# A change to a kernel

A Trainium2 kernel in raw Bass. Each change is traced through the code before it is run; then its result is given, and at the end why.

## The inputs

From the reference program:

~~~python
D_MODEL = 1024
BATCH = 1
SEQ = 512
DEPTH = 2
GROUP_WIDTH = 256
MIX_WIDTH = 4 * GROUP_WIDTH
NORM_EPS = 1e-6
SSM_HEADS = 4
SSM_HEAD_DIM = 64
SSM_GROUPS = 2
SSM_STATE = 64
SSM_CONV = 4
SSM_CHUNK = 128
SSM_XBC = SSM_HEADS * SSM_HEAD_DIM + 2 * SSM_GROUPS * SSM_STATE
SSM_IN = GROUP_WIDTH + SSM_XBC + SSM_HEADS
LRU_BLOCKS = 4
LRU_BLOCK_DIM = 64
LRU_CONV = 4
LRU_C = 8.0
LRU_IN = 2 * GROUP_WIDTH
RWKV_HEADS = 4
RWKV_HEAD_DIM = 64
RWKV_DECAY_LORA = 64
RWKV_ICLR_LORA = 64
RWKV_GATE_LORA = 128
RWKV_GN_EPS = 64e-5
RWKV_IN = 3 * GROUP_WIDTH + RWKV_DECAY_LORA + RWKV_ICLR_LORA + RWKV_GATE_LORA
NSA_HEADS = 4
NSA_HEAD_DIM = 64
NSA_CMP_STRIDE = 16
NSA_CMP_LEN = 2 * NSA_CMP_STRIDE
NSA_CMP_HIDDEN = 256
NSA_SEL_BLOCK = 64
NSA_SEL_TOPN = 16
NSA_WINDOW = 512
NSA_Q_BLOCK = 128
NSA_FORCE = 1e4
NSA_IN = NSA_HEADS * NSA_HEAD_DIM + 6 * NSA_HEAD_DIM + 3 * NSA_HEADS
N_IN = SSM_IN + LRU_IN + RWKV_IN + NSA_IN
PEER_HEADS = 8
PEER_NKEYS = 128
PEER_KEY_DIM = 128
~~~

The reference program's inputs, by name, type and shape:

~~~text
x: float32 [1, 512, 1024]
mix_norm: float32 [2, 1024]
w_in: float32 [2, 1024, 2960]
w_out: float32 [2, 1024, 1024]
ssm_conv_w: float32 [2, 4, 512]
ssm_conv_b: float32 [2, 512]
ssm_dt_bias: float32 [2, 4]
ssm_a_log: float32 [2, 4]
ssm_d: float32 [2, 4]
ssm_norm: float32 [2, 256]
lru_conv_w: float32 [2, 4, 256]
lru_conv_b: float32 [2, 256]
lru_wa: float32 [2, 4, 64, 64]
lru_ba: float32 [2, 4, 64]
lru_wi: float32 [2, 4, 64, 64]
lru_bi: float32 [2, 4, 64]
lru_lambda: float32 [2, 256]
rwkv_mu: float32 [2, 1024]
rwkv_w0: float32 [2, 256]
rwkv_w2: float32 [2, 64, 256]
rwkv_a0: float32 [2, 256]
rwkv_a2: float32 [2, 64, 256]
rwkv_g2: float32 [2, 128, 256]
rwkv_kk: float32 [2, 256]
rwkv_ka: float32 [2, 256]
rwkv_rk: float32 [2, 4, 64]
rwkv_ln_w: float32 [2, 256]
rwkv_ln_b: float32 [2, 256]
nsa_cmp_pos: float32 [2, 2, 32, 64]
nsa_cmp_w1: float32 [2, 2, 2048, 256]
nsa_cmp_w2: float32 [2, 2, 256, 64]
ffn_norm: float32 [2, 1024]
peer_wq: float32 [2, 1024, 2048]
peer_keys: float32 [2, 8, 2, 128, 128]
peer_u: float32 [2, 16384, 1024]
peer_v: float32 [2, 16384, 1024]
final_norm: float32 [1024]
~~~

## The kernel

This version passes the check below. Parts that the changes do not touch are left out, as marked.

~~~python
import math
from contextlib import ExitStack, contextmanager
import numpy as np
import concourse.bass as bass
from concourse import mybir
F32 = mybir.dt.float32
F32R = mybir.dt.float32r
U32 = mybir.dt.uint32
ALU = mybir.AluOpType
ACT = mybir.ActivationFunctionType
AX = mybir.AxisListType
P = 128
SEQ = 512
# ... lines 14 to 22 left out
T_Q, T_CMP, T_KSKW, T_VSVW = 19, 21, 22, 23
# ... lines 24 to 28 left out
    at = 0
# ... lines 30 to 40 left out
def stage(nc, *names):
    with ExitStack() as held:
        sems = {n: held.enter_context(nc.semaphore(n)) for n in names}
        with nc.Block() as block:
            yield block, sems
        engines = (nc.sync, nc.scalar, nc.vector, nc.tensor, nc.gpsimd)
        for n, s in enumerate(sems.values()):
            engines[n % len(engines)].sem_clear(s)
        nc.all_engine_barrier()
def in_order(engine, done):
    count = [0]
    def step(instruction):
        count[0] += 1
        instruction.then_inc(done, 1)
        engine.wait_ge(done, count[0])
    return step
def make_constants(nc, k, x):
    with stage(nc, "const_done", "x_in") as (block, s):
# ... lines 59 to 63 left out
        def _(pool):
            step = in_order(pool, s["const_done"])
            step(nc.gpsimd.memset(k.ones[:, :], 1.0))
            def keep(out, src, pattern, base, mult, op=ALU.is_ge, fill=0.0):
                step(nc.gpsimd.affine_select(out=out, in_=src, compare_op=op, fill=fill, base=base,
# ... lines 69 to 86 left out
def norm_and_transpose(nc, k, gain, hi, lo, weights, layer_tile, beside, late=None):
    ON_DVE = (2, 4, 6)
    with stage(nc, "weights_in", "beside_in", "zeroed", "squares", "dve_squares", "variance", "deviation", "inverse", "scaled", "turned",
               "hi_done", "late_act", "late_dve", "lo_done") as (block, s):
        @block.sync
        def _(sp):
            for dst, src in beside:
                sp.dma_start(dst, src).then_inc(s["beside_in"], 16)
# ... lines 95 to 98 left out
        if late is None:
            @block.gpsimd
            def _(pool):
                nc.gpsimd.memset(k.cols[:, :, 0:LEAD], 0.0).then_inc(s["zeroed"], 1)
# ... lines 103 to 119 left out
        def _(dve):
# ... lines 121 to 132 left out
            for b in range(DB):
# ... lines 134 to 136 left out
                nc.vector.scalar_tensor_tensor(out=lo[:, b, :], in0=k.bank[b][:, :], scalar=k.vec[:, gain + b:gain + b + 1],
                                               in1=hi[:, b, :].bitcast(F32), op0=ALU.mult, op1=ALU.subtract).then_inc(s["lo_done"], 1)
# ... lines 139 to 149 left out
def three_products(nc, out, left, right, first, last):
    nc.tensor.matmul(out, left[0], right[0], start=first, stop=False)
    nc.tensor.matmul(out, left[0], right[1], start=False, stop=False)
    return nc.tensor.matmul(out, left[1], right[0], start=False, stop=last)
def project(nc, k, weights, layer_tile, n_tiles, out, lead, x_hi, x_lo, beside=None):
    per = SLOTS
    trips = n_tiles // per
    with ExitStack() as held:
        w_hi = held.enter_context(nc.sbuf_tensor(f"w_hi{n_tiles}", [P, 2, DM], F32R))
        w_lo = held.enter_context(nc.sbuf_tensor(f"w_lo{n_tiles}", [P, 2, DM], F32R))
        with stage(nc, "tile_done", "act_out", "dve_out", "hi_done", "lo_done", *[f"weights_in{u}" for u in range(per)],
# ... lines 161 to 171 left out
            def _(sp):
                for u in range(per):
                    sp.sem_inc(loaded[u], 16)
# ... lines 175 to 180 left out
            def _(pe):
                def trip(it, last_trip):
                    for u in range(per):
                        pe.wait_ge(s["lo_done"], it * per + (u + 1))
                        pe.wait_ge(s["dve_out"] if u % 2 else s["act_out"], it * (per // 2) + (u // 2 + 1))
                        for b in range(DB):
                            c = slice(b * P, (b + 1) * P)
# ... lines 188 to 200 left out
            def place(it, u):
                at = it * per + u
                at = slice(at, at + 1) if isinstance(it, int) else bass.ds(at, 1)
                return out[:, at, lead:lead + SEQ].rearrange("p a t -> p (a t)")
            @block.scalar
            def _(act):
                def hi(it, u):
                    act.wait_ge(loaded[u % per], it * 16 + 16 * (u // per + 1))
                    nc.scalar.copy(w_hi[:, u % 2, :], k.ring[:, u % per, :]).then_inc(s["hi_done"], 1)
                act.sem_inc(s["act_out"], per // 2)
                hi(0, 0)
                hi(0, 1)
                def trip(it, last_trip):
                    for u in range(per):
# ... lines 215 to 217 left out
                        if u % 2 == 0:
                            nc.scalar.copy(place(it, u), k.bank[u][:, :]).then_inc(s["act_out"], 1)
# ... lines 220 to 223 left out
            def _(dve):
                def low(it, u):
                    dve.wait_ge(s["hi_done"], it * per + (u + 1))
                    nc.vector.tensor_tensor(w_lo[:, u % 2, :], k.ring[:, u % per, :], w_hi[:, u % 2, :].bitcast(F32),
                                            ALU.subtract).then_inc(s["lo_done"], 1)
                dve.sem_inc(s["dve_out"], per // 2)
# ... lines 230 to 241 left out
def lay_out(a):
    L = DEPTH
# ... lines 244 to 260 left out
    rows = lambda v: np.broadcast_to(v[:, None, :], (L, P, v.shape[1]))
    vecs = np.concatenate([
# ... lines 263 to 268 left out
        rows(a["ssm_dt_bias"]), rows(a["ssm_a_log"]),
# ... lines 270 to 288 left out
def conv(nc, k, step, out, tile, weight, bias):
    src = k.cols[:, tile, :]
    step(nc.vector.tensor_scalar(out, src[:, LEAD - 3:LEAD - 3 + SEQ], k.vec[:, weight:weight + 1],
                                 k.vec[:, bias:bias + 1], ALU.mult, ALU.add))
    for tap in range(1, 4):
        step(nc.vector.scalar_tensor_tensor(out=out, in0=src[:, LEAD - 3 + tap:LEAD - 3 + tap + SEQ],
# ... lines 295 to 307 left out
def ssd_mixer(nc, k, xbc, sz):
    H = SSD_HEADS
    with ExitStack() as held:
        def sb(name, shape):
            return held.enter_context(nc.sbuf_tensor(name, shape, F32))
        c_pad = sb("ssd_c_pad", [P, 2, SEQ])
        decay = k.wide[:, 2:4, :].rearrange("p a c -> p (a c)").rearrange("p (t h l) -> p t h l", t=TT, h=H)
        row_decay = k.xT[:, 0:4, :].rearrange("p t (h l) -> p t h l", h=H)
        scores = k.xT[:, 4:8, :].rearrange("p t (h l) -> p t h l", h=H)
# ... lines 317 to 326 left out
        with stage(nc, "dve_done",
                   "sums", "cs_out", "diffs", "exps", "row_exps", "turned", "xdt_ready", "c_ready", "gram",
# ... lines 329 to 331 left out
            def _(act):
# ... lines 333 to 337 left out
                nc.scalar.activation(to_end[:, :], to_end[:, :], ACT.Exp).then_inc(s["exps"], 1)
                act.wait_ge(s["diffs"], 2)
                nc.scalar.activation(decay, decay, ACT.Exp).then_inc(s["exps"], 1)
                for g in range(2):
                    act.wait_ge(s["gated"], g + 1)
                    nc.scalar.activation(k.xT[:, g, :], y[:, g, :], ACT.Square).then_inc(s["squared"], 1)
# ... lines 344 to 346 left out
            def _(dve):
                step = in_order(dve, s["dve_done"])
# ... lines 349 to 354 left out
                for t in range(TT):
                    dve.wait_ge(s["row_exps"], t + 1)
                    last = nc.vector.tensor_tensor(v4(to_end)[:, t, :],
                                                   k.bank[t][:, :].rearrange("p (h l) -> p h l", h=H)[:, :, P - 1],
                                                   v4(cs)[:, t, :], ALU.subtract)
                last.then_inc(s["diffs"], 1)
                for t in range(TT):
                    for h in range(H):
                        last = nc.vector.tensor_scalar(decay[:, t, h, :], k.bank[t][:, h * P:(h + 1) * P],
                                                       cs[:, t * H + h:t * H + h + 1], 0.0, ALU.subtract, ALU.min)
# ... lines 365 to 381 left out
                dve.wait_ge(s["exps"], 1)
# ... lines 383 to 386 left out
                dve.wait_ge(s["exps"], 2)
# ... lines 388 to 423 left out
            def _(pe):
                nc.tensor.matmul(k.bank[4][:, 0:TT * H], k.upper[:, :], da[:, :], start=True, stop=True).then_inc(s["sums"], 1)
# ... lines 426 to 459 left out
                for g in range(2):
                    pe.wait_ge(s["squared"], g + 1)
                    for t in range(TT):
                        last = nc.tensor.matmul(k.bank[0][:, g * TT + t:g * TT + t + 1], k.xT[:, g, t * P:(t + 1) * P], k.ones[:, 0:1],
# ... lines 464 to 472 left out
class MixersBeside:
# ... lines 474 to 479 left out
    def __init__(self, nc, k, held, xbc, silu_z):
        def sb(name, shape):
            return held.enter_context(nc.sbuf_tensor(name, shape, F32))
# ... lines 483 to 485 left out
        self.nc, self.k, self.step = nc, k, None
        self.xr, self.rate, self.gate_i, self.a = (k.wide[:, n, :].rearrange("p (i t) -> p i t", t=SEQ) for n in range(4))
        self.th, self.den, self.gel, self.scan = (k.xT[:, 2 * n:2 * n + 2, :] for n in range(4))
# ... lines 489 to 507 left out
    def scalar(self, act, s, tile):
# ... lines 509 to 512 left out
        if tile in (12, 13):
            i = tile - 12
            act.wait_ge(s["gates_sum"], i + 1)
            for n, (dst, b) in enumerate(((self.rate, "lru_ba"), (self.gate_i, "lru_bi"))):
# ... lines 517 to 539 left out
    def vector(self, dve, s, tile):
# ... lines 541 to 543 left out
        step, x_pad, xr, gate_i, den = self.step, self.x_pad, self.xr, self.gate_i, self.den
# ... lines 545 to 552 left out
        if tile == 7:
            for i in range(2):
                step(nc.vector.tensor_copy(x_pad[0:64, i, 0, :], xr[0:64, i, :]))
                step(nc.vector.tensor_copy(x_pad[64:128, i, 1, :], xr[64:128, i, :]))
                dve.sem_inc(s["x_ready"], 1)
        if tile in self.CONV_AFTER:
# ... lines 559 to 562 left out
            dve.sem_inc(s["conv_done"], 1)
# ... lines 564 to 612 left out
            step(nc.vector.tensor_tensor(k.mixed[:, 2:4, :], self.scan, self.gel, ALU.mult))
DECAY = math.exp(-0.5)
CH = 32
NCH = SEQ // CH
def rwkv_prepare(nc, k, r):
    pair = lambda ap: ap.rearrange("p i t -> p (i t)")
    mix = r.mix
    slot = lambda i: k.cols[:, i:i + 2, LEAD:LEAD + SEQ]
    vec = lambda name, i: k.vec[:, VEC[name] + i:VEC[name] + i + 1]
    shifted = k.cols[:, T_R:T_R + 8, LEAD - 1:LEAD - 1 + SEQ]
    now = k.cols[:, T_R:T_R + 8, LEAD:LEAD + SEQ]
    diff = k.cols[:, 0:8, LEAD:LEAD + SEQ]
    sig_w, a, bonus, g = k.xT[:, 6:8, :], k.xT[:, 2:4, :], k.xT[:, 0:2, :], k.xT[:, 4:6, :]
# ... lines 626 to 637 stand in the diff
            nc.scalar.activation(r.lpad[0:64, 0, :], mix[0:64, 6, :], ACT.Tanh).then_inc(s["lora_in"], 1)
            nc.scalar.activation(mix[:, 7, :], mix[:, 7, :], ACT.Sigmoid).then_inc(s["lora_in"], 1)
            for i in range(2):
                act.wait_ge(s["lora_out"], 3 * i + 1)
                nc.scalar.activation(sig_w[:, i, :], k.bank[i][:, :], ACT.Sigmoid, bias=vec("w0", i)).then_inc(s["gates"], 1)
                act.wait_ge(s["lora_out"], 3 * i + 2)
                nc.scalar.activation(a[:, i, :], k.bank[2 + i][:, :], ACT.Sigmoid, bias=vec("a0", i)).then_inc(s["gates"], 1)
            act.wait_ge(s["mixed_in"], 1)
            for i in range(2):
                nc.scalar.activation(kk[:, i, :], mix[:, 2 + i, :], ACT.Copy, scale=vec("kk", i)).then_inc(s["kk_ready"], 1)
            act.wait_ge(s["kk_ready"], 2)
            nc.scalar.activation(tmp, kk, ACT.Square).then_inc(s["kk_sq"], 1)
            act.wait_ge(s["lora_out"], 6)
            for i in range(2):
                nc.scalar.copy(g[:, i, :], k.bank[4 + i][:, :]).then_inc(s["gates"], 1)
            act.wait_ge(s["scanned"], 1)
            nc.scalar.activation(pdec, total, ACT.Exp, scale=-DECAY).then_inc(s["exps"], 1)
            nc.scalar.activation(inv, total, ACT.Exp, scale=DECAY).then_inc(s["exps"], 1)
# ... lines 656 to 668 stand in the diff
            def mixed(i):
                step(nc.vector.scalar_tensor_tensor(out=mix[:, i, :], in0=diff[:, i, :], scalar=vec("mu", i),
                                                    in1=now[:, i, :], op0=ALU.mult, op1=ALU.add))
            def low_rank_inputs():
                mixed(6)
                mixed(7)
                dve.wait_ge(s["zeroed"], 1)
                nc.vector.tensor_copy(r.lpad[64:128, 1, :], mix[64:128, 6, :]).then_inc(s["padded"], 1)
                dve.wait_ge(s["padded"], 1)
            for tiles in (slice(6, 8), slice(0, 6)):
                step(nc.vector.tensor_tensor(diff[:, tiles, :], shifted[:, tiles, :], now[:, tiles, :], ALU.subtract))
                if tiles.start == 6:
                    low_rank_inputs()
            for i in (2, 3, 0, 1, 4, 5):
                mixed(i)
                if i == 3:
                    dve.sem_inc(s["mixed_in"], 1)
            dve.wait_ge(s["kk_sum"], 1)
            nc.vector.tensor_scalar(k.dt[:, :], k.bank[6][:, 0:4 * TT], 1e-30, None, ALU.max).then_inc(s["kk_var"], 1)
# ... lines 688 to 691 left out
            nc.vector.tensor_tensor(prev, total, sig_w, ALU.subtract).then_inc(s["scanned"], 1)
            step(nc.vector.tensor_scalar(k.stat[:, 16:18], k.vec[:, VEC["ka"]:VEC["ka"] + 2], -1.0, 1.0, ALU.mult, ALU.add))
            for i in range(2):
                step(nc.vector.tensor_scalar(bonus[:, i, :], a[:, i, :], vec("ka", i), k.stat[:, 16 + i:17 + i], ALU.mult, ALU.add))
            dve.wait_ge(s["kk_dev"], 1)
            step(nc.vector.tensor_scalar(k.dt[:, :], k.dt[:, :], 1e-12, None, ALU.max))
            nc.vector.reciprocal(k.dt[:, :], k.dt[:, :]).then_inc(s["kk_inv"], 1)
            step(nc.vector.tensor_tensor(mix[:, 2:4, :], mix[:, 2:4, :], bonus, ALU.mult))
            for i in range(2):
                dve.wait_ge(s["kk_wide"], i + 1)
                step(nc.vector.tensor_tensor(kk[:, i, :], kk[:, i, :], k.bank[6 + i][:, :], ALU.mult))
            for i in range(2):
                nc.vector.scalar_tensor_tensor(out=tmp[:, i, :], in0=mix[:, i, :], scalar=vec("rk", i),
                                               in1=mix[:, 2 + i, :], op0=ALU.mult, op1=ALU.mult).then_inc(s["rk_ready"], 1)
# ... lines 706 to 717 stand in the diff
                dve.wait_ge(s["rk_sum"], i + 1)
                step(nc.vector.tensor_tensor(bonus[:, i, :], k.bank[i][:, :], mix[:, 4 + i, :], ALU.mult))
        @block.tensor
        def _(pe):
            pe.wait_ge(s["lora_in"], 2)
            for i in range(2):
                for n, rhs in ((0, r.lpad[:, 0, :]), (1, r.lpad[:, 1, :]), (2, mix[:, 7, :])):
                    w = k.lora[:, (n // 2) * 256 + i * P:(n // 2) * 256 + (i + 1) * P]
                    nc.tensor.matmul(k.bank[2 * n + i][:, :], w, rhs, start=True, stop=True).then_inc(s["lora_out"], 1)
            pe.wait_ge(s["kk_sq"], 1)
            for i in range(2):
                for t in range(TT):
# ... lines 730 to 733 left out
            pe.wait_ge(s["kk_inv"], 1)
            for i in range(2):
# ... lines 736 to 740 left out
                last.then_inc(s["kk_wide"], 1)
            pe.wait_ge(s["rk_ready"], 2)
            for i in range(2):
                nc.tensor.matmul(k.bank[i][:, :], k.same[64][:, :], tmp[:, i, :], start=True, stop=True).then_inc(s["rk_sum"], 1)
def rwkv_chunks(nc, k, r):
    N, NT, A16, A32, B, C, D, N2, N2T, INT, IN2 = m = [r.m[:, i, :, :] for i in range(11)]
    IN4, XT, T, Q, W, T2, Q2, Q3 = m[8], m[0], m[7], m[1], m[9], m[10], m[8], m[7]
    of_pair = lambda i: slice(2 * i, 2 * i + 2)
    mid = lambda i: (k.bank[3 * i], k.bank[3 * i + 1], k.bank[3 * i + 2], k.bank[6 + i])
    two = lambda bank, at: bank[:, at:at + 256].rearrange("p (h t) -> p h t", h=2)
    bc = lambda mask: mask.unsqueeze(1).to_broadcast([P, 2, P])
    ident2 = bc(k.ident[:, :])
    PE_STEPS = ("gram", "n2", "n4", "tq", "bv", "w", "tq2", "w2", "q3", "ut", "ta", "local")
    DVE_STEPS = ("n", "int", "n2", "a_d", "in4", "b_c", "t", "tq2", "q3", "rg", "h")
    ACT_STEPS = ("turn", "n2t", "xt", "q", "bv", "w", "w2", "u", "y")
    POOL_STEPS = ("beta_v", "u")
    def after(engine, sem, steps, name, t):
        engine.wait_ge(sem, t * len(steps) + steps.index(name) + 1)
    with stage(nc, "zeroed", "dve_done", "act_done",
               *[f"{name}{i}" for i in range(2) for name in ("turned", "product", "dve_kept", "act_kept", "pool_kept")]) as (block, s):
        pe_did = lambda e, i, name, t: after(e, s[f"product{i}"], PE_STEPS, name, t)
        dve_did = lambda e, i, name, t: after(e, s[f"dve_kept{i}"], DVE_STEPS, name, t)
        act_did = lambda e, i, name, t: after(e, s[f"act_kept{i}"], ACT_STEPS, name, t)
        pool_did = lambda e, i, name, t: after(e, s[f"pool_kept{i}"], POOL_STEPS, name, t)
        pairs = range(2)
        @block.tensor
        def _(pe):
            mm = nc.tensor.matmul
            def turn(i, t):
                c = slice(t * P, (t + 1) * P)
# ... lines 771 to 776 stand in the diff
            for i in pairs:
# ... lines 778 to 791 stand in the diff
                    act_did(pe, i, "turn", t)
                    for h, o, q in of_heads(i):
                        mm(X[:, o], NT[:, h, :], N[:, h, :], start=True, stop=True)
                        last = mm(V[:, o], N[:, h, :], NT[:, h, :], start=True, stop=True)
                    last.then_inc(s[f"product{i}"], 1)
                for i in pairs:
                    X, Y, Z, V = mid(i)
                    dve_did(pe, i, "n2", t)
                    act_did(pe, i, "n2t", t)
                    for h, o, q in of_heads(i):
                        mm(X[:, o], N2T[:, h, :], N2[:, h, :], start=True, stop=True)
                        last = mm(V[:, o], IN2[:, h, :], INT[:, h, :], start=True, stop=True)
                    last.then_inc(s[f"product{i}"], 1)
                for i in pairs:
                    X, Y, Z, V = mid(i)
                    dve_did(pe, i, "in4", t)
                    act_did(pe, i, "xt", t)
                    for h, o, q in of_heads(i):
                        mm(Y[:, o], XT[:, h, :], IN4[:, h, :], start=True, stop=True)
                        last = mm(X[:, o], IN4[:, h, :], XT[:, h, :], start=True, stop=True)
                    last.then_inc(s[f"product{i}"], 1)
                for i in pairs:
                    X, Y, Z, V = mid(i)
                    dve_did(pe, i, "b_c", t)
                    for h, o, q in of_heads(i):
                        last = mm(V[:, q], B[:, h, :], r.vT[:, h, :], start=True, stop=True)
                    last.then_inc(s[f"product{i}"], 1)
                for i in pairs:
                    X, Y, Z, V = mid(i)
                    dve_did(pe, i, "t", t)
                    for h, o, q in of_heads(i):
                        last = mm(Z[:, o], A16[:, h, :], T[:, h, :], start=True, stop=True)
                    last.then_inc(s[f"product{i}"], 1)
                for i in pairs:
                    X, Y, Z, V = mid(i)
                    act_did(pe, i, "w", t)
                    for h, o, q in of_heads(i):
                        mm(Y[:, o], Q[:, h, :], W[:, h, :], start=True, stop=True)
                        last = mm(X[:, o], W[:, h, :], Q[:, h, :], start=True, stop=True)
                    last.then_inc(s[f"product{i}"], 1)
                for i in pairs:
                    X, Y, Z, V = mid(i)
                    dve_did(pe, i, "tq2", t)
                    for h, o, q in of_heads(i):
                        last = mm(Z[:, o], A32[:, h, :], T2[:, h, :], start=True, stop=True)
                    last.then_inc(s[f"product{i}"], 1)
                for i in pairs:
                    X, Y, Z, V = mid(i)
                    act_did(pe, i, "w2", t)
                    for h, o, q in of_heads(i):
                        last = mm(V[:, o], W[:, h, :], Q2[:, h, :], start=True, stop=True)
                    last.then_inc(s[f"product{i}"], 1)
                for i in pairs:
                    X, Y, Z, V = mid(i)
                    dve_did(pe, i, "q3", t)
                    act_did(pe, i, "bv", t)
                    for h, o, q in of_heads(i):
                        last = mm(Z[:, o], Q3[:, h, :], r.bva[:, h, :], start=True, stop=True)
                    last.then_inc(s[f"product{i}"], 1)
                    if t < TT - 1:
                        turn(i, t + 1)
                for i in pairs:
                    X, Y, Z, V = mid(i)
                    act_did(pe, i, "u", t)
                    pool_did(pe, i, "beta_v", t)
                    for h, o, q in of_heads(i):
                        mm(Y[q, 0:P], r.taT[:, h, :], D[:, h, :], start=True, stop=True)
                        mm(Y[q, P:3 * P], r.taT[:, h, :], r.beta_c[:, h, :, :].rearrange("p c d -> p (c d)"), start=True, stop=True)
                        mm(Z[q, 0:P], r.vT[:, h, :], C[:, h, :], start=True, stop=False)
                        last = mm(Z[q, 0:P], r.uT[:, h, :], D[:, h, :], start=False, stop=True)
                    last.then_inc(s[f"product{i}"], 1)
                for i in pairs:
                    X, Y, Z, V = mid(i)
                    pool_did(pe, i, "u", t)
                    for h, o, q in of_heads(i):
                        mm(X[q, 0:256], r.kapT[:, h, :], r.v_c[:, h, :, :].rearrange("p c d -> p (c d)"), start=True, stop=False)
                        last = mm(X[q, 0:256], r.betT[:, h, :], r.u_c[:, h, :, :].rearrange("p c d -> p (c d)"), start=False, stop=True)
                    last.then_inc(s[f"product{i}"], 1)
        @block.vector
        def _(dve):
            step = in_order(dve, s["dve_done"])
# ... lines 873 to 875 left out
            step(nc.vector.tensor_tensor(mk[:, 2, :], k.same[16][:, :], k.same[8][:, :], ALU.subtract))
            step(nc.vector.tensor_tensor(mk[:, 2, :], mk[:, 2, :], k.strict[:, :], ALU.mult))
            step(nc.vector.tensor_tensor(mk[:, 3, :], k.same[32][:, :], k.same[16][:, :], ALU.subtract))
# ... lines 879 to 881 left out
            tt = nc.vector.tensor_tensor
            for t in range(TT):
                c = slice(t * P, (t + 1) * P)
                for i in pairs:
                    X, Y, Z, V = mid(i)
                    hh = of_pair(i)
                    pe_did(dve, i, "gram", t)
                    step(tt(N[:, hh, :], two(X, 0), bc(mk[:, 0, :]), ALU.mult))
                    tt(NT[:, hh, :], two(Y, 0), bc(mk[:, 1, :]), ALU.mult).then_inc(s[f"dve_kept{i}"], 1)
                    dve_did(dve, i, "n", t)
                    tt(INT[:, hh, :], NT[:, hh, :], ident2, ALU.add).then_inc(s[f"dve_kept{i}"], 1)
                for i in pairs:
                    X, Y, Z, V = mid(i)
# ... lines 895 to 897 left out
                    tt(IN2[:, hh, :], two(X, 0), ident2, ALU.add).then_inc(s[f"dve_kept{i}"], 1)
                    tt(A16[:, hh, :], two(Y, 0), bc(mk[:, 2, :]), ALU.mult)
                    tt(A32[:, hh, :], two(Y, 0), bc(mk[:, 3, :]), ALU.mult)
                    tt(D[:, hh, :], two(Y, 256), bc(mk[:, 5, :]), ALU.mult).then_inc(s[f"dve_kept{i}"], 1)
                for i in pairs:
                    X, Y, Z, V = mid(i)
                    hh = of_pair(i)
                    pe_did(dve, i, "n4", t)
                    tt(IN4[:, hh, :], two(X, 0), ident2, ALU.add).then_inc(s[f"dve_kept{i}"], 1)
                    tt(B[:, hh, :], two(Z, 0), bc(mk[:, 4, :]), ALU.mult)
                    tt(C[:, hh, :], two(Z, 256), bc(mk[:, 5, :]), ALU.mult).then_inc(s[f"dve_kept{i}"], 1)
                for i in pairs:
                    X, Y, Z, V = mid(i)
                    pe_did(dve, i, "tq", t)
                    nc.vector.tensor_copy(T[:, of_pair(i), :], two(Y, 0)).then_inc(s[f"dve_kept{i}"], 1)
                for i in pairs:
                    X, Y, Z, V = mid(i)
                    hh = of_pair(i)
                    act_did(dve, i, "q", t)
                    pe_did(dve, i, "tq2", t)
                    step(tt(T2[:, hh, :], T[:, hh, :], two(Y, 0), ALU.subtract))
                    tt(Q2[:, hh, :], Q[:, hh, :], two(X, 0), ALU.subtract).then_inc(s[f"dve_kept{i}"], 1)
                for i in pairs:
                    X, Y, Z, V = mid(i)
                    hh = of_pair(i)
                    pe_did(dve, i, "q3", t)
                    dve_did(dve, i, "tq2", t)
                    tt(Q3[:, hh, :], Q2[:, hh, :], two(V, 0), ALU.subtract).then_inc(s[f"dve_kept{i}"], 1)
                if t == 0:
                    dve.wait_ge(s["zeroed"], 1)
# ... lines 928 to 934 stand in the diff
                        last = tt(r.G(i, t)[q, :, q], k.ident[q, q].unsqueeze(1).to_broadcast([64, 4, 64]), gp[q, :, :], ALU.subtract)
                    last.then_inc(s[f"dve_kept{i}"], 1)
                for i in pairs:
                    X, Y, Z, V = mid(i)
                    pe_did(dve, i, "local", t)
                    hp = X[:, 0:256].rearrange("p (c v) -> p c v", c=4)
                    for e in range(2):
                        q = slice(64 * e, 64 * e + 64)
                        last = tt(r.H(i, t)[q, :, q], hp[q, :, :], r.p_end[q, i, 4 * t:4 * t + 4].unsqueeze(2).to_broadcast([64, 4, 64]), ALU.mult)
                    last.then_inc(s[f"dve_kept{i}"], 1)
        @block.scalar
        def _(act):
            step = in_order(act, s["act_done"])
            cp = nc.scalar.copy
            heads = lambda bank, at: bank[:, at:at + P].rearrange("p (h d) -> p h d", h=2)
            for t in range(TT):
                c = slice(t * P, (t + 1) * P)
                for i in pairs:
                    X, Y, Z, V = mid(i)
# ... lines 954 to 957 left out
                    step(cp(r.bva[:, hh, 64:128], heads(V, 0)))
                    step(cp(r.betT[:, hh, :], heads(V, P)))
                    step(cp(r.kapT[:, hh, :], heads(V, 2 * P)))
                    cp(r.vT[:, hh, :], heads(V, 3 * P)).then_inc(s[f"act_kept{i}"], 1)
                for name, after_step, dst, at in (("n2t", "n2", N2T, 3), ("xt", "n4", XT, 3), ("q", "tq", Q, 0)):
                    for i in pairs:
                        pe_did(act, i, after_step, t)
                        cp(dst[:, of_pair(i), :], two(mid(i)[at], 0)).then_inc(s[f"act_kept{i}"], 1)
                for i in pairs:
                    pe_did(act, i, "bv", t)
                    cp(r.bva[:, of_pair(i), 0:64], heads(mid(i)[3], 0)).then_inc(s[f"act_kept{i}"], 1)
                for after_step in ("w", "w2"):
                    for i in pairs:
                        pe_did(act, i, after_step, t)
                        cp(W[:, of_pair(i), :], two(mid(i)[2], 0)).then_inc(s[f"act_kept{i}"], 1)
                for i in pairs:
                    hh, Z = of_pair(i), mid(i)[2]
                    pe_did(act, i, "ut", t)
                    step(nc.scalar.activation(r.uT[:, hh, :], two(Z, 0)[:, :, 0:64], ACT.Copy, scale=-1.0))
                    cp(r.taT[:, hh, :], two(Z, 0)[:, :, 64:128]).then_inc(s[f"act_kept{i}"], 1)
                for i in pairs:
                    pe_did(act, i, "ta", t)
                    cp(k.mixed[:, 4 + i, c], mid(i)[2][:, 0:P]).then_inc(s[f"act_kept{i}"], 1)
        @block.gpsimd
        def _(pool):
            rows = k.same[32][:, :].rearrange("p (c w) -> p c w", w=CH)[:, :, 0]
            def spread(dst, src, i):
                for h in range(2 * i, 2 * i + 2):
                    last = nc.gpsimd.tensor_tensor(dst[:, h, :, :], src[:, h, :].unsqueeze(1).to_broadcast([P, 4, 64]),
                                                   rows.unsqueeze(2).to_broadcast([P, 4, 64]), ALU.mult)
                return last
            nc.gpsimd.memset(k.cols[:, 0:16, LEAD:LEAD + SEQ], 0.0).then_inc(s["zeroed"], 1)
            for t in range(TT):
                for i in pairs:
                    act_did(pool, i, "turn", t)
                    spread(r.beta_c, r.betT, i)
                    spread(r.v_c, r.vT, i).then_inc(s[f"pool_kept{i}"], 1)
                for i in pairs:
                    act_did(pool, i, "u", t)
                    spread(r.u_c, r.uT, i).then_inc(s[f"pool_kept{i}"], 1)
def rwkv_mixer(nc, k, r):
    with ExitStack() as held:
# ... lines 1000 to 1010 stand in the diff
            rwkv_prepare(nc, k, r)
        r.m = sb("rw_m", [P, 11, 4, P])
        r.bva = sb("rw_bva", [P, 4, P])
        r.betT = sb("rw_betT", [P, 4, 64])
        r.kapT = sb("rw_kapT", [P, 4, 64])
        r.vT = sb("rw_vT", [P, 4, 64])
        r.uT = sb("rw_uT", [P, 4, 64])
        r.taT = sb("rw_taT", [P, 4, 64])
        r.beta_c = sb("rw_beta_c", [P, 4, 4, 64])
        r.v_c = sb("rw_v_c", [P, 4, 4, 64])
        r.u_c = sb("rw_u_c", [P, 4, 4, 64])
        rwkv_chunks(nc, k, r)
NBLK = 32
def attention(nc, k, a):
# ... lines 1025 to 1030 left out
    S, X, PT = 3, 3, 2
    with stage(nc, "dve_done", "pool_done", "bias_ready", "moved", "keys_ready", "values_turned", "values_ready",
               "gate_ready", "scores", "read", "biased", "exps", "inverse", "scaled", "turned", "kept", "summed", "w1_in",
# ... lines 1034 to 1043 left out
        def _(pool):
# ... lines 1045 to 1052 left out
            for u, (qt, h, br) in enumerate(units):
# ... lines 1054 to 1058 left out
        def _(dve):
            step = in_order(dve, s["dve_done"])
# ... lines 1061 to 1068 left out
            for u, (qt, h, br) in enumerate(units):
# ... lines 1070 to 1079 left out
                if u >= 1:
                    dve.wait_ge(s["exps"], u)
# ... lines 1082 to 1084 left out
                elif u in gather:
                    v, half = gather[u]
                    q, at = slice(64 * v, 64 * v + 64), LEAD + 16 * half
                    src = k.cols[q, T_CMP, at:at + 31 * 16].rearrange("p (n j) -> p j n", j=16)
                    pos = k.vec[q, VEC["pos"] + 16 * half:VEC["pos"] + 16 * half + 16].unsqueeze(2).to_broadcast([64, 16, 31])
                    nc.vector.tensor_tensor(a.blocks[q, v, 16 * half:16 * half + 16, 0:31], src, pos, ALU.add).then_inc(s["blocks_ready"], 1)
            dve.wait_ge(s["exps"], n)
# ... lines 1092 to 1096 left out
        def _(act):
            nc.scalar.activation(a.gate[:, :, :], k.smallT[:, :, 4:16], ACT.Sigmoid).then_inc(s["gate_ready"], 1)
            for i in range(n + 2):
                if i < n:
                    act.wait_ge(s["biased"], i + 1)
                    w = a.weights[:, i % X, 0:width(i)]
                    nc.scalar.activation(w, w, ACT.Exp, bias=a.neg_max[:, i:i + 1],
                                         accum_out=a.total[:, i:i + 1]).then_inc(s["exps"], 1)
                u = i - 2
                if u >= 0:
# ... lines 1107 to 1109 left out
                    nc.scalar.copy(a.turned[:, u % PT, 0:width(u)], k.bank[3 + u % PT][:, 0:width(u)]).then_inc(s["kept"], 1)
# ... lines 1111 to 1151 left out
def carry_and_compressed(nc, k, r, a, w_out):
    H = 4
    y = k.mixed[:, 4:6, :]
    bonus, g = k.xT[:, 0:2, :], k.xT[:, 4:6, :]
    dev, sq = k.wide[:, 2, :].rearrange("p (i t) -> p i t", t=SEQ), k.wide[:, 3, :].rearrange("p (i t) -> p i t", t=SEQ)
    M = a.w1[:, 0:2 * NCH * P].rearrange("p (i c v) -> p i c v", i=2, v=P)
    with ExitStack() as held:
        def sb(name, shape):
            return held.enter_context(nc.sbuf_tensor(name, shape, F32))
# ... lines 1161 to 1171 left out
        with stage(nc, "dve_done", "carried", "stepped", "y_done", "y_ready", "mean_sum", "dev_ready", "squares", "var_sum",
                   "var_ready", "root", "inverse", "var_wide", "dist_ready", "hidden_ready", "kv_sum", "kv_ready",
                   "scores", "shifted", "exps", "weights_ready", "turned", "kept", "summed", "rows_in") as (block, s):
# ... lines 1175 to 1184 left out
            def _(dve):
                step = in_order(dve, s["dve_done"])
                rows = lambda t: t[:, :, :].unsqueeze(2).to_broadcast([P, TT, H, NBLK])
# ... lines 1188 to 1197 left out
                def compressed(c):
# ... lines 1199 to 1205 left out
                    if c == 3:
# ... lines 1207 to 1211 left out
                        dve.sem_inc(s["kv_ready"], 1)
# ... lines 1213 to 1219 left out
                    if c == 8:
                        step(nc.vector.tensor_tensor(w[:, :, :, :], w[:, :, :, :], rows(hide), ALU.add))
                        step(nc.vector.tensor_reduce(out=mx[:, :], in_=flat, axis=AX.X, op=ALU.max))
                    if c == 9:
                        nc.vector.tensor_tensor(flat, flat, mx[:, :].unsqueeze(2).to_broadcast([P, TT * H, NBLK]), ALU.subtract).then_inc(s["shifted"], 1)
                    if c == 11:
                        dve.wait_ge(s["exps"], 1)
                        step(nc.vector.tensor_tensor(w[:, :, :, :], w[:, :, :, :], rows(valid), ALU.mult))
# ... lines 1228 to 1263 left out
            def _(act):
# ... lines 1265 to 1268 left out
                nc.scalar.activation(flat, flat, ACT.Exp).then_inc(s["exps"], 1)
# ... lines 1270 to 1275 left out
            def _(pe):
# ... lines 1277 to 1298 left out
                for c in range(1, NCH):
# ... lines 1300 to 1304 left out
                    for i in range(2):
                        last = nc.tensor.matmul(k.bank[4 + i][:, c * CH:(c + 1) * CH], M[:, i, c, :],
                                                r.rho[:, i, c * CH:(c + 1) * CH], start=True, stop=True)
# ... lines 1308 to 1334 left out
def nsa_mixer(nc, k, r, A, l):
    with ExitStack() as held:
        def sb(name, shape):
            return held.enter_context(nc.sbuf_tensor(name, shape, F32))
        a = Named()
        row = lambda name: A[name][bass.ds(l, 1), :, :].rearrange("a p c -> (a p) c")
# ... lines 1341 to 1345 left out
        with ExitStack() as first:
            fb = lambda name, shape: first.enter_context(nc.sbuf_tensor(name, shape, F32))
# ... lines 1348 to 1350 left out
            a.alibi = [k.xT[:, n, :] for n in (2, 3, 6, 7)]
# ... lines 1352 to 1358 left out
def output_projection(nc, k, A, l):
    with ExitStack() as held:
        def sb(name, shape):
            return held.enter_context(nc.sbuf_tensor(name, shape, F32R))
        w_hi, w_lo = sb("out_w_hi", [P, 2, DM]), sb("out_w_lo", [P, 2, DM])
        m_hi, m_lo = sb("out_m_hi", [P, 2, SEQ]), sb("out_m_lo", [P, 2, SEQ])
        with stage(nc, "block_done", "hi_done", "lo_done", "added", "weights_in0", "weights_in1", "weights_in2", "weights_in3") as (block, s):
            loaded = (s["weights_in0"], s["weights_in1"], s["weights_in2"], s["weights_in3"])
            @block.sync
            def _(sp):
                for c in range(SLOTS):
                    sp.sem_inc(loaded[c], 16)
# ... lines 1371 to 1374 left out
            def _(act):
                for c in range(DB):
# ... lines 1377 to 1379 left out
                    nc.scalar.copy(m_hi[:, c % 2, :], k.mixed[:, c, :])
                    nc.scalar.copy(w_hi[:, c % 2, :], k.ring[:, c % SLOTS, :]).then_inc(s["hi_done"], 1)
            @block.tensor
            def _(pe):
                for c in range(DB):
                    pe.wait_ge(s["lo_done"], c + 1)
                    for t in range(TT):
                        for half in range(2):
                            token, o = slice(t * P, (t + 1) * P), slice(half * 512, (half + 1) * 512)
# ... lines 1389 to 1392 left out
            def _(dve):
                for c in range(DB):
                    dve.wait_ge(s["hi_done"], c + 1)
                    nc.vector.tensor_tensor(m_lo[:, c % 2, :], k.mixed[:, c, :], m_hi[:, c % 2, :].bitcast(F32), ALU.subtract)
                    nc.vector.tensor_tensor(w_lo[:, c % 2, :], k.ring[:, c % SLOTS, :], w_hi[:, c % 2, :].bitcast(F32),
                                            ALU.subtract).then_inc(s["lo_done"], 1)
                dve.wait_ge(s["block_done"], DB)
                for t in range(TT):
                    for half in range(2):
                        o = slice(half * 512, (half + 1) * 512)
# ... lines 1403 to 1435 left out
def steps_until(beat):
# ... lines 1437 to 1440 left out
    first = chosen // 3
    if beat <= TILES_AT - 4:
        return first + (beat - chosen) * 3 // 4
    first += (TILES_AT - 4 - chosen) * 3 // 4
    if beat <= TILES_AT:
        return first + beat - (TILES_AT - 4)
    first += 4
    return first + (min(beat, BEATS) - TILES_AT) * (STEPS - first) // TILES
# ... lines 1449 to 1470 left out
def query_and_rank(nc, k, p, A, l, x_hi, x_lo, w_hi, w_lo):
    tiles = 2 * HEADS
    with stage(nc, "tile_done", "q_out", "scores", "ranked", "dve_done", "hi_done", "lo_done", "gain_in", "x_ready",
# ... lines 1474 to 1483 left out
        def _(act):
            def high(n):
                if n >= SLOTS:
                    act.wait_ge(loaded[n % SLOTS], 16 * (n // SLOTS))
                nc.scalar.copy(w_hi[:, n % 2, :], k.ring[:, n % SLOTS, :]).then_inc(s["hi_done"], 1)
            high(0)
            high(1)
            for n in range(tiles):
# ... lines 1492 to 1496 left out
                nc.scalar.copy(p.q[:, n % 2, :], k.bank[n % 4][:, :]).then_inc(s["q_out"], 1)
        @block.gpsimd
        def _(pool):
            for n in range(tiles):
                pool.wait_ge(s["hi_done"], n + 1)
                nc.gpsimd.tensor_tensor(w_lo[:, n % 2, :], k.ring[:, n % SLOTS, :], w_hi[:, n % 2, :].bitcast(F32),
                                        ALU.subtract).then_inc(s["lo_done"], 1)
# ... lines 1504 to 1508 left out
        def _(pe):
# ... lines 1510 to 1517 left out
            for n in range(tiles):
# ... lines 1519 to 1521 left out
                for b in range(DB):
                    c = slice(b * P, (b + 1) * P)
# ... lines 1524 to 1530 left out
        def _(dve):
            mark, settle = counted(dve, s["dve_done"])
# ... lines 1533 to 1550 left out
def choose_chunk(nc, k, p, s, dve, mark, settle, t):
# ... lines 1552 to 1556 left out
    sums = p.sums[:, :, :, :].rearrange("p h a b -> p (h a b)")[:, 0:HEADS * PAIRS].rearrange("p (h n) -> p h n", h=HEADS)
    for at, rows, cols in ((0, slice(0, 4), TOP), (4 * TOP, slice(4, TOP), 4)):
        n = rows.stop - rows.start
        mark(nc.vector.tensor_tensor(sums[:, :, at:at + n * cols].rearrange("p h (a b) -> p h a b", b=cols),
                                     best[:, :, 0, rows].unsqueeze(3).to_broadcast([P, HEADS, n, cols]),
# ... lines 1562 to 1565 left out
    for first in range(0, HEADS, 4):
        heads = range(first, first + 4)
# ... lines 1568 to 1584 left out
    nc.vector.tensor_tensor(gate, p.top[:, :, :], p.top[:, :, 0:1].to_broadcast([P, HEADS, TOP]), ALU.subtract).then_inc(s["shifted"], 1)
# ... lines 1586 to 1619 left out
    if sparse:
        mark(nc.vector.tensor_scalar(chosen[:, 1, :], chosen[:, 1, :], k.first_row[:, 0:1], None, ALU.add))
        settle()
        nc.vector.scalar_tensor_tensor(out=p.rows[:, t, :], in0=chosen[:, 0, :], scalar=float(P), in1=chosen[:, 1, :],
# ... lines 1624 to 1626 left out
    dve.wait_ge(s["exps"], nth + 1)
# ... lines 1628 to 1634 left out
def experts(nc, k, p, A, l):
    with stage(nc, "dve_done", "shifted", "exps", "indexed", "chosen", "turned", "kept", "hot1", "hot2", "hot1_act", "spread", "copied",
# ... lines 1637 to 1642 left out
        u_raw = k.xT[:, :, :].rearrange("p b t -> p (b t)").rearrange("p (n c) -> p n c", n=U_RING)
# ... lines 1644 to 1693 left out
        def _(pool):
            def gather(n):
# ... lines 1696 to 1700 left out
                nc.gpsimd.indirect_dma_start(out=p.slots[:, n % ROW_SLOTS, :], out_offset=None, in_=A["peer_uv"],
                                             in_offset=bass.IndirectOffsetOnAxis(ap=p.rows[:, t, pick:pick + 1], axis=0),
# ... lines 1703 to 1729 left out
        def _(pe):
# ... lines 1731 to 1737 left out
            def spread_quad(q):
# ... lines 1739 to 1746 left out
                last.then_inc(s["spread"], 1)
# ... lines 1748 to 1802 left out
        def _(act):
            def exps(t):
                gate = p.gate[:, t, :] if t < SPARSE else p.chosen[:, 2, :]
                act.wait_ge(s["shifted"], ORDER.index(t) + 1)
                nc.scalar.activation(gate, gate, ACT.Exp).then_inc(s["exps"], 1)
# ... lines 1808 to 1830 left out
            def copy_quad(q):
                g = q // 4
                act.wait_ge(s["spread"], q + 1)
# ... lines 1834 to 1863 left out
        def _(dve):
            mark, settle = counted(dve, s["dve_done"])
            def hots(q):
                if q % (QUADS // 2) == 0:
                    dve.wait_ge(s["kept"], q // (QUADS // 2) + 1)
                if q >= 2:
                    dve.wait_ge(s["spread"], q - 1)
# ... lines 1871 to 1950 left out
def peer(nc, k, A, l, gates):
    with ExitStack() as held:
        def sb(name, shape, dt=F32):
            return held.enter_context(nc.sbuf_tensor(name, shape, dt))
# ... lines 1955 to 1960 left out
        with ExitStack() as first:
            def fb(name, shape, dt=F32):
                return first.enter_context(nc.sbuf_tensor(name, shape, dt))
# ... lines 1964 to 1972 left out
        p.sums = sb("peer_sums", [P, HEADS, TOP, TOP])
# ... lines 1974 to 1980 left out
        p.rows = sb("peer_rows", [P, SPARSE, PICKS], U32)
# ... lines 1982 to 1992 left out
def final_norm(nc, k, A, out):
    with stage(nc, "gain_in", "squares", "variance", "deviation", "dve_done", "normed", "stored") as (block, s):
        @block.sync
        def _(sp):
            sp.dma_start(k.xT[:, 0:2, :].rearrange("p a c -> p (a c)"), A["final_norm"].to_broadcast([P, DM])).then_inc(s["gain_in"], 16)
# ... lines 1998 to 2022 left out
def program(nc, A, out):
    ctx = ExitStack()
    with ctx:
        def sb(name, shape, dt=F32):
            return ctx.enter_context(nc.sbuf_tensor(name, shape, dt))
        k = Named()
        k.h = sb("h", [P, TT, DM])
        k.xT = sb("xT", [P, DB, SEQ])
# ... lines 2031 to 2044 left out
        k.same = {b: sb(f"same{b}", [P, P]) for b in (8, 16, 32, 64)}
# ... lines 2046 to 2049 left out
        k.bank = [ctx.enter_context(nc.psum_tensor(f"bank{i}", [P, 512], F32)) for i in range(8)]
# ... lines 2051 to 2053 left out
        with nc.Fori(0, DEPTH) as l:
            with ExitStack() as held:
                k.cols = held.enter_context(nc.sbuf_tensor("cols", [P, N_COLS, LEAD + SEQ], F32))
# ... lines 2057 to 2086 left out
~~~

## The check

Each version is built for the chip and then run in the instruction-level simulator with its race detector on. The run must end, and the outputs must be finite and agree with the reference within bounds. A version can fail by a data race, a semaphore race, a deadlock, NaN or inf, wrong values, a read of memory that it has not written, or a refusal by the build. The simulator fills memory that was never written with NaN and refuses most reads of bytes that still belong to an earlier tile.

## Change 1, to the kernel above

~~~diff
--- before.py
+++ after.py
@@ -626,12 +626,10 @@
     total, inv, prev, tmp, kk = slot(0), slot(2), slot(4), slot(6), slot(8)
     pdec = slot(10)
     with stage(nc, "dve_done", "mixed_in", "padded", "lora_in", "lora_out", "gates", "kk_ready", "kk_sq", "kk_sum",
-               "kk_var", "kk_dev", "kk_inv", "kk_wide", "scanned", "exps", "rk_ready", "rk_sum", "zeroed", "operands", "spread") as (block, s):
+               "kk_var", "kk_dev", "kk_inv", "kk_wide", "scanned", "exps", "rk_ready", "rk_sum", "zeroed") as (block, s):
         @block.gpsimd
         def _(pool):
             nc.gpsimd.memset(r.lpad[:, :, :], 0.0).then_inc(s["zeroed"], 1)
-            nc.gpsimd.memset(r.b_pad[:, :, :, :].rearrange("p i n t -> p (i n t)"), 0.0).then_inc(s["zeroed"], 1)
-            nc.gpsimd.memset(r.a_pad[:, :, :, :].rearrange("p i n t -> p (i n t)"), 0.0).then_inc(s["zeroed"], 1)
         @block.scalar
         def _(act):
             act.wait_ge(s["padded"], 1)
@@ -656,13 +654,6 @@
             nc.scalar.activation(prev, prev, ACT.Exp, scale=-DECAY).then_inc(s["exps"], 1)
             act.wait_ge(s["kk_var"], 1)
             nc.scalar.activation(k.dt[:, :], k.dt[:, :], ACT.Sqrt).then_inc(s["kk_dev"], 1)
-            act.wait_ge(s["zeroed"], 3)
-            for n, (pad, at, src) in enumerate(((r.b_pad, 0, r.beta), (r.a_pad, 0, r.alpha), (r.a_pad, 2, r.rho))):
-                act.wait_ge(s["operands"], n + 1)
-                for i in range(2):
-                    for e in range(2):
-                        q = slice(64 * e, 64 * e + 64)
-                        nc.scalar.copy(pad[q, i, at + e, :], src[q, i, :]).then_inc(s["spread"], 1)
         @block.vector
         def _(dve):
             step = in_order(dve, s["dve_done"])
@@ -706,12 +697,9 @@
             dve.wait_ge(s["exps"], 3)
             step(nc.vector.tensor_tensor(a, a, kk, ALU.mult))
             step(nc.vector.tensor_tensor(r.beta, a, inv, ALU.mult))
-            dve.sem_inc(s["operands"], 1)
             step(nc.vector.tensor_tensor(r.alpha, kk, prev, ALU.mult))
-            dve.sem_inc(s["operands"], 1)
             dve.wait_ge(s["rk_ready"], 2)
-            step(nc.vector.tensor_tensor(r.rho, mix[:, 0:2, :], pdec, ALU.mult))
-            dve.sem_inc(s["operands"], 1)
+            step(nc.vector.tensor_tensor(r.rho_raw, mix[:, 0:2, :], pdec, ALU.mult))
             step(nc.vector.tensor_tensor(r.kappa, mix[:, 2:4, :], inv, ALU.mult))
             step(nc.vector.tensor_copy(r.p_end[:, :, :], pdec.rearrange("p i (c w) -> p i c w", w=CH)[:, :, :, CH - 1]))
             for i in range(2):
@@ -771,6 +759,8 @@
                 for n, src in enumerate((r.alpha, r.beta, r.kappa, r.mix[:, 4:6, :])):
                     last = nc.tensor.transpose(k.bank[6 + i][:, n * P:(n + 1) * P], src[:, i, c], k.ident[:, :])
                 last.then_inc(s[f"turned{i}"], 1)
+            rows = lambda e: slice(64 * e, 64 * e + 64)
+            heads_of = lambda bank, e: bank[:, :].rearrange("p (n e t) -> p n e t", n=2, e=2)[:, :, e, :]
             def of_heads(i):
                 for e in range(2):
                     yield 2 * i + e, slice(e * P, (e + 1) * P), slice(64 * e, 64 * e + 64)
@@ -778,14 +768,24 @@
                 turn(i, 0)
             for t in range(TT):
                 c = slice(t * P, (t + 1) * P)
-                for i in pairs:
-                    X, Y, Z, V = mid(i)
-                    if t:
-                        dve_did(pe, i, "h", t - 1)
-                        act_did(pe, i, "y", t - 1)
-                    mm(X[:, 0:256], r.alpha[:, i, c], r.b_pad[:, i, :, c], start=True, stop=True)
-                    mm(Y[:, :], r.beta[:, i, c], r.a_pad[:, i, :, c], start=True, stop=True)
-                    mm(Z[:, :], r.kappa[:, i, c], r.a_pad[:, i, :, c], start=True, stop=True).then_inc(s[f"product{i}"], 1)
+                for first, second in ((0, 1), (1, 0)):
+                    if t and first == 0:
+                        for i in pairs:
+                            dve_did(pe, i, "rg", t - 1)
+                    for i, e in ((first, 0), (second, 1)):
+                        mm(heads_of(mid(i)[1], e), r.beta[rows(e), i, c], r.ar[rows(e), i, :, c], start=True, stop=True)
+                    if t and first == 0:
+                        for i in pairs:
+                            act_did(pe, i, "y", t - 1)
+                    for i, e in ((first, 0), (second, 1)):
+                        mm(heads_of(mid(i)[2], e), r.kappa[rows(e), i, c], r.ar[rows(e), i, :, c], start=True, stop=True)
+                    if t and first == 0:
+                        for i in pairs:
+                            dve_did(pe, i, "h", t - 1)
+                    for i, e in ((first, 0), (second, 1)):
+                        last = mm(mid(i)[0][:, e * P:(e + 1) * P], r.alpha[rows(e), i, c], r.beta[rows(e), i, c], start=True, stop=True)
+                        if first == 1:
+                            last.then_inc(s[f"product{i}"], 1)
                 for i in pairs:
                     X, Y, Z, V = mid(i)
                     dve_did(pe, i, "n", t)
@@ -928,7 +928,7 @@
                 for i in pairs:
                     X, Y, Z, V = mid(i)
                     pe_did(dve, i, "ta", t)
-                    step(tt(r.rho[:, i, c], r.rho[:, i, c], Y[:, 0:P], ALU.subtract))
+                    step(tt(r.rho[:, i, c], r.rho_raw[:, i, c], Y[:, 0:P], ALU.subtract))
                     gp = Y[:, P:3 * P].rearrange("p (c v) -> p c v", c=4)
                     for e in range(2):
                         q = slice(64 * e, 64 * e + 64)
@@ -1000,11 +1000,11 @@
         def sb(name, shape):
             return held.enter_context(nc.sbuf_tensor(name, shape, F32))
         r.mix = k.wide[:, :, :].rearrange("p a c -> p (a c)").rearrange("p (i t) -> p i t", t=SEQ)
-        r.rho, r.kappa, r.beta, r.alpha = r.mix[:, 0:2, :], r.mix[:, 2:4, :], k.xT[:, 2:4, :], k.xT[:, 6:8, :]
+        r.rho, r.kappa, r.beta = r.mix[:, 0:2, :], r.mix[:, 2:4, :], k.xT[:, 2:4, :]
         r.G = lambda i, t: k.cols[:, 4 * i + t, LEAD:LEAD + SEQ].rearrange("p (c v) -> p c v", v=P)
         r.H = lambda i, t: k.cols[:, 8 + 4 * i + t, LEAD:LEAD + SEQ].rearrange("p (c v) -> p c v", v=P)
-        r.a_pad = sb("rw_a_pad", [P, 2, 4, SEQ])
-        r.b_pad = sb("rw_b_pad", [P, 2, 2, SEQ])
+        r.ar = sb("rw_ar", [P, 2, 2, SEQ])
+        r.alpha, r.rho_raw = r.ar[:, :, 0, :], r.ar[:, :, 1, :]
         r.masks = sb("rw_masks", [P, 6, P])
         with ExitStack() as first:
             r.lpad = first.enter_context(nc.sbuf_tensor("rw_lpad", [P, 2, SEQ], F32))
~~~

### Trace

1. The diff, hunk by hunk.
   - Prepare stage: semaphores `operands` and `spread` go, as do the pool memsets of `b_pad` and `a_pad`. `zeroed` now ends at 1.
   - ACT in prepare: the wait `zeroed` 3, three `operands` waits and twelve copies into the pads go.
   - DVE in prepare: three `sem_inc` on `operands` go, and the product with `pdec` is written to `r.rho_raw`.
   - PE in chunks: helpers `rows` and `heads_of` are added.
   - PE gram step: three K=128 matmuls per pair become six K=64 matmuls per pair, in banks 0 to 5. Waits on `rg`, `y` and `h` are split, and `product{i}` moves to the last X matmul.
   - DVE `rg` step: reads `rho_raw`, writes `rho`.
   - Mixer: `rw_a_pad` and `rw_b_pad` go. `rw_ar` [P,2,2,512] comes, with `alpha` and `rho_raw` as views of it.

2. Space. Per partition the pads took 2·4·512·4 = 16384 and 2·2·512·4 = 8192 bytes. `rw_ar` takes 8192, so use falls by 16 KiB.

3. Prepare semaphores. Does any remaining wait need `zeroed` above 1? The DVE wait in `low_rank_inputs` is `dve.wait_ge(s["zeroed"], 1)`, and the remaining memset is of `lpad`, the buffer that wait protects. The printed waits on `operands` and the increments of `spread` are all removed with their names. ACT now ends its printed work at `kk_dev`, whose wait `kk_var` 1 is incremented by DVE's max on `k.dt`.

4. Who writes `ar` before the first read? `step(nc.vector.tensor_tensor(r.alpha, kk, prev, ALU.mult))` fills `ar[:, :, 0, :]` and the `rho_raw` line fills `ar[:, :, 1, :]`, both [P,2,512] and equal in shape to their inputs. All 128 partitions and 512 tokens are covered. `in_order` waits for each, and the stage ends with a barrier before chunks begins. No zeros are needed, because no padded half remains.

5. Is `rho` read before it is written? Its bytes are `mix[:, 0:2, :]`. In prepare these hold r, read by the `tmp` products and by the `rho_raw` product. In chunks the printed accesses to `r.rho` are only the DVE write. For t=0..3 and i=0,1 that write covers every 128-token slice, so `carry_and_compressed`, which reads `r.rho[:, i, c * CH:...]`, gets the corrected values. `wide` outlives `rwkv_mixer`. `alpha` no longer lives in `xT[:, 6:8]`, and its printed readers are the transposes and the gram matmuls of X, Y and Z, all inside the mixer. Omitted lines cannot be checked for another use.

6. Did the pads carry a snapshot that is now lost? `rho` used to be updated in place while the pad kept the raw value. Now Y and Z read `ar[:, i, 1, c]`, which no chunk instruction writes, and the update goes elsewhere. The raw values persist for all trips.

7. Values and columns. Old Y columns came from pad slots 0..3: alpha e=0 at 0, alpha e=1 at 128, rho e=0 at 256, rho e=1 at 384. `heads_of(bank, e)` gives columns n·256 + e·128 with n=0 for alpha and 1 for rho: for e=1, 128..255 and 384..511. These are the same places. The output is [128,2,128] and the moving operand `r.ar[rows(e), i, :, c]` is [64,2,128], 256 columns and within one bank. `mid(i)[1]` is Y and `[2]` is Z. X receives alpha_eᵀ·beta_e at e·128, equal to the old product over a zero-padded beta. All 512 columns of Y and Z and the 256 used of X are written.

8. Operand legality. For e=1 both stationary and moving operands start at partition 64 with 64 rows, and outputs start at partition 0. The Trainium skill on TensorE allows row tile positions taken from the start partition at 32-row steps. Operands are fp32 in SBUF and output is fp32 in PSUM.

9. Written bits. The second head's `start=True` clears the whole bank's bits. Each product is one complete matmul, so no partial sum is open. Data of the first head remains, as the Trainium skill on PSUM says only bits are cleared.

10. Row tiles in one bank. Two writes to one bank and quadrant from different row tiles of one tiling mode must not be in flight together. Order in a trip: Y0e0, Y1e1, Z0e0, Z1e1, X0e0, X1e1, Y1e0, Y0e1, Z1e0, Z0e1, X1e0, X0e1. Neighbours use banks 1,4,2,5,0,3,4,1,5,2,3,0, never equal. Could Y1e0 overlap Y1e1? Between them Z1e1 and X1e1 use the same rows 64..127 as Y1e1 and must stream after it, and Y1e0 issues after X1e1. Starts and ends are in program order. For pair 0, Y0e0 and Y0e1 are separated by Z0e0 and X0e0 on row tile 0. X1e1 to X1e0 and X0e0 to X0e1 have four and six matmuls between. The next write to bank 0, in `n2`, waits for DVE `n`, which itself waited for `gram`.

11. Bank reuse at t=1. Y: are readers finished? DVE reads Y at `n`, `a_d`, `t`, `tq2` and `rg`, and ACT's reads are of X, Z and V. The wait `dve_did(pe, i, "rg", 0)` asks for 10 on `dve_kept{i}`, the tenth of eleven increments. Z: DVE reads it at `b_c`, ACT at `w`, `w2`, `u` and finally `y`. `act_did "y"` asks for 9 of nine. X: the last reader is the H computation, and `dve_did "h"` asks for 11. Waits for both pairs precede each first write, so the crossed order (pair 1 in pass one) is covered. At t=3 the values are 32, 27 and 33 for t−1=2. Pass two needs no further wait, since PE queue order follows.

12. Can the later `h` wait let PE overwrite Y while DVE still uses it? DVE between `rg` and `h` reads X and `p_end` only. Both `rg` waits cover the Y reads, because the counted G operation comes after the completed `rho` step.

13. Signals. `last.then_inc` runs only for `first == 1`: `product1` at X1e0, `product0` at X0e1, once per trip. All earlier matmuls of each pair precede it, and TensorE matmuls complete in program order, so the `gram` count of 1 + 12t is sound. DVE reads pair 1 only after its wait on `product0`, raised at X0e1, and the banks differ as well (3, 4 against 0).

14. Deadlock? At t=1 PE needs `rg`, `y`, `h` of t=0. These need `ta` and `local` of t=0, already issued ahead of the gram step, and the pool's `u`, which needs ACT's `u`, also earlier. No trip-1 work is needed.

15. Reuse of shared SBUF. N, NT, C, D and the A matrices are rewritten by DVE only after `gram` of the new trip, which PE completes after `ta` and `local` of the old one. The ACT turn copies depend on omitted lines 954 to 957, which the change leaves alone; in each trip the PE waits moved here come after the `turn` of that trip's own chunk.

16. Weighing. No fault follows from the printed lines. The riskiest new access is the K=64 row-tiled writing of both heads into one bank, closed by the crossed order `((0, 1), (1, 0))`, which keeps the same bank's row tiles at least four matmuls apart. Next comes the early write of Y, closed by the `rg` waits. The forecast is that it passes.

Verdict before the run: it passes the check (chance of passing: 88 in 100).

### Result

The version failed with a data race.

~~~text
PsumBankConflict: PSUM bank conflict (core 0): PE WRITE(bank4) and the earlier PE WRITE(bank4) both use PSUM bank 4, partitions 0-31, and nothing orders them: the earlier instruction is PE instruction #742 and engine PE is only synchronized with PE instructions through #732. PSUM collision: two Tensor Engine matmuls from different row tiles (stationary operands at SBUF partitions 64 and 0, tiling mode 64x128) write the same PSUM bank quadrant (partitions 0-127 and 0-127) without ordering. The PE array runs different row tiles of one tiling mode concurrently; on trn2 this is NRT error 1004 (PSUM_COLLISION) at 4 or more fp32 columns per matmul and silently wrong sums at 1-2 columns.
Prior Instruction I-1658 :  PE Matmult out=[dt.float32@bank4_set+128:[[512, 128], [256, 2], [1, 128]]] in=[dt.float32@rw_ar_set+132096:[[2048, 64], [512, 2], [1, 128]], dt.float32@xT_set+263680:[[4096, 64], [1, 128]]] start_tensor_calc=True stop_tensor_calc=True tile_size=(64, 128) tile_position=(64, 0) 
Current Instruction I-1663 :  PE Matmult out=[dt.float32@bank4_set:[[512, 128], [256, 2], [1, 128]]] in=[dt.float32@rw_ar_set+1024:[[2048, 64], [512, 2], [1, 128]], dt.float32@xT_set+1536:[[4096, 64], [1, 128]]] start_tensor_calc=True stop_tensor_calc=True tile_size=(64, 128) tile_position=(0, 0) 
~~~

## Trying a fix

Both instructions are gram products of pair 1 at t=0. I-1658 is Y1e1: `rw_ar_set+132096` is 64·2048+1024, so row tile 64, bank 4 from column 128. I-1663 is Y1e0: `rw_ar_set+1024`, row tile 0, same bank. Between them stand Z0e0, Z1e1, X0e0 and X1e1 without a wait on a PE completion; the `rg`, `y` and `h` waits fall in pass one and only when t is nonzero. Distance in the queue orders nothing across row tiles, contrary to step 10. The added loop `for first, second in ((0, 1), (1, 0)):` set it off; banks 0 to 5 all share the slip. A repair can make PE wait for both row tiles of pass one before pass two, in every trip. One wait between passes covers all six banks and keeps the K=64 products.

~~~diff
--- before.py
+++ after.py
@@ -745,5 +745,5 @@
     def after(engine, sem, steps, name, t):
         engine.wait_ge(sem, t * len(steps) + steps.index(name) + 1)
-    with stage(nc, "zeroed", "dve_done", "act_done",
+    with stage(nc, "zeroed", "dve_done", "act_done", "crossed",
                *[f"{name}{i}" for i in range(2) for name in ("turned", "product", "dve_kept", "act_kept", "pool_kept")]) as (block, s):
         pe_did = lambda e, i, name, t: after(e, s[f"product{i}"], PE_STEPS, name, t)
@@ -770,4 +770,6 @@
                 c = slice(t * P, (t + 1) * P)
                 for first, second in ((0, 1), (1, 0)):
+                    if first == 1:
+                        pe.wait_ge(s["crossed"], 2 * t + 2)
                     if t and first == 0:
                         for i in pairs:
@@ -785,6 +787,5 @@
                     for i, e in ((first, 0), (second, 1)):
                         last = mm(mid(i)[0][:, e * P:(e + 1) * P], r.alpha[rows(e), i, c], r.beta[rows(e), i, c], start=True, stop=True)
-                        if first == 1:
-                            last.then_inc(s[f"product{i}"], 1)
+                        last.then_inc(s[f"product{i}"] if first == 1 else s["crossed"], 1)
                 for i in pairs:
                     X, Y, Z, V = mid(i)
~~~

X0e0 and X1e1 close pass one on row tiles 0 and 64; each raises `crossed`, and PE waits for 2t+2, that is 2, 4, 6, 8, before Y1e0. Matmuls complete in order, so the Y and Z writes are covered too. The increments precede the wait and need nothing later, so no deadlock arises. `product{i}` still rises once per trip. One more semaphore is cleared by the stage. A different fault hidden behind this one remains the main risk, and a small one. Chance of passing: 90 in 100.

The patched version passed the check.

The pass confirms that the `crossed` wait orders both row tiles in all six banks; the patched version was not run on a chip. It cures the fault and keeps the K=64 products. "before pass two" asks too much: each bank needs only its own pass-one write complete.

## Why change 1 failed

The Trainium skill on PSUM leaves it to software to synchronize different row tiles that write one bank. Disjoint columns do not help, since the unit is bank and quadrant. The original gram matmuls used all 128 rows, hence no separate row tiles.

On a chip, writes that overlap in this way raise error 1004. Whether these two overlap, with four matmuls between them, is not run and not settled.

The trace in hindsight. The forecast was wrong. Step 10 named the exact pair and the right rule, then closed it with "must stream after it" and "Starts and ends are in program order". The quoted order is true for TensorE matmuls, but it does not say that one ends before the next starts. The Trainium skill on TensorE shows row tiles starting about 4 ns apart while each is still streaming. Spacing was taken as synchronization, though the PSUM rule asks software for it.

The second pass had no wait at any `t`, and at `t` = 0 `if t and first == 0` skips every wait of the gram step. The same gap stood for banks 1, 5, 2, 3 and 0, which the patched version also covers. Step 16 repeated the error by calling the crossed order the line that closes the risk. The bank list and the distances of four and six in step 10 recount correctly.

To carry over. When matmuls from different row tiles of one tiling mode write one PSUM bank quadrant, as after a K=128 matmul is split, look for a completion wait or an explicit drain between those writes. Matmuls placed between them, and program-ordered starts and ends, do not replace it.
